# A change to a kernel

A Trainium2 kernel in raw Bass. Each change is traced through the code before it is run; then its result is given, and at the end why.

## The inputs

From the reference program:

~~~python
D_MODEL = 2048
BATCH = 1
SEQ = 256
DEPTH = 1
D_MIX = D_MODEL
D_RWKV = D_MIX // 2
RWKV_HEAD = 64
RWKV_HEADS = D_RWKV // RWKV_HEAD
D_POOL = D_MIX - D_RWKV
POOL_WINDOWS = (2, 4, 8, 16)
N_POOL_GROUPS = len(POOL_WINDOWS)
POOL_GROUP = D_POOL // N_POOL_GROUPS
DECAY_LORA = max(32, int(round(1.8 * D_RWKV ** 0.5 / 32)) * 32)
AAA_LORA = max(32, int(round(1.8 * D_RWKV ** 0.5 / 32)) * 32)
GATE_LORA = max(32, int(round(0.6 * D_RWKV ** 0.8 / 32)) * 32)
RWKV_SPLITS = (D_RWKV, 2 * D_RWKV, 3 * D_RWKV, 3 * D_RWKV + DECAY_LORA, 3 * D_RWKV + DECAY_LORA + AAA_LORA)
N_RWKV_COLS = 3 * D_RWKV + DECAY_LORA + AAA_LORA + GATE_LORA
D_IN = N_RWKV_COLS + D_POOL
D_FF = ((8 * D_MODEL // 3 + 255) // 256) * 256
CONV_WIDTH = 3
N_MOD = 6
RMS_EPS = 1e-6
GN_EPS = 64e-5
L2_EPS = 1e-12
ROPE_THETA = 500000.0
NORM_EPS = 1e-6
BLOCK = 128
MAX_POS_OFFSET = 1024
MLA_HEADS = D_MODEL // 128
MLA_NOPE = 128
MLA_ROPE = 64
MLA_V = 128
MLA_QK = MLA_NOPE + MLA_ROPE
def setup_inputs(seed=0):
    out = dict(first_inputs(seed))
    for name, value in second_inputs(seed + 1).items():
        if name != "x":
            out[name + "_2"] = value
    return out
def setup_inputs(seed=0):
    import zlib
    import numpy as np
    out = dict(_drawn_inputs(seed))
    spreads = {}
    factors = {'b_ada': 3.097,
     'w2': 2.704,
     'a0': 4.572,
     'ln_x_w': 4.393,
     'ln_x_b': 8.0,
     'pool_b': 8.0,
     'conv_b': 8.0,
     'g_pre_2': 4.044,
     'g_post_2': 5.399,
     'g_kv_2': 8.0}
    for name, (base, spread) in spreads.items():
        noise = np.random.default_rng([zlib.crc32(name.encode()), seed]).standard_normal(out[name].shape)
        drawn = base * np.exp(spread * noise) if base else spread * noise
        out[name] = jnp.asarray(drawn.astype(out[name].dtype))
    for name, factor in factors.items():
        out[name] = (out[name] * factor).astype(out[name].dtype)
    return out
~~~

## The kernel

This version passes the check below. Parts that the changes do not touch are left out, as marked.

~~~python
from contextlib import ExitStack
import concourse.bass as bass
from concourse import mybir
F32 = mybir.dt.float32
F32R = mybir.dt.float32r
I32 = mybir.dt.int32
ACT = mybir.ActivationFunctionType
ALU = mybir.AluOpType
AX = mybir.AxisListType
P = 128
T = 256
D = 2048
DT = D // P
RT = 8
CH = 64
# ... lines 16 to 33 left out
    def up(self, name, k=1):
        self.n[name] = self.n.get(name, 0) + k
        return self.n[name]
    def at(self, name):
        return self.n.get(name, 0)
# ... lines 39 to 42 left out
    first = len(keys)
    keys += [("w_out", k) for k in range(16)]
    for i in range(12):
        up = [("up", i, k) for k in range(8)] if i < 11 else []
# ... lines 47 to 82 left out
def program(nc, xT_in, consts, att_consts, params, pos, w_ada, w_in, w2, a2, g2, pool_w, w_out, w_up, w_down,
            w_ada2, w_in2, w_kvb, w_mla, w_dil, w_o, out):
    ctx = ExitStack()
    with ctx:
        ctx.enter_context(nc.sbuf_tensor("arena", [P, (229344 - 16512) // 4 - 8], F32))
        def at(name, kb, shape, dt=F32):
            return nc.alloc_sbuf_tensor_at(name, shape, dt, offset=BASE + int(kb * KB))
        def sem(name):
            return ctx.enter_context(nc.semaphore(name))
        def sems(name, n):
            return [sem(f"{name}{k}") for k in range(n)]
        W0 = 96
        xT = at("xT", 0, [P, DT, T])
# ... lines 96 to 99 left out
        AD = [at(f"ada{k}", 16 + 8 * k, [P, 2048]) for k in range(4)]
# ... lines 101 to 103 left out
        mod = at("mod", 92.5, [P, 9 * DT])
        cact = at("cact", 93.25, [P, 32])
        small = at("small", 93.5, [P, 64])
# ... lines 107 to 139 left out
        M24 = at("M24", 48, [P, 2, RT, 2, CH])
        M35 = at("M35", 56, [P, 2, RT, 2, CH])
        X = at("X", 64, [P, 2, RT, CH])
        XT = at("XT", 68, [P, 2, RT, CH])
        T1 = at("T1", 72, [P, 2, RT, CH])
# ... lines 145 to 151 stand in the diff
        rstd = at("rstd", W0 + 88, [P, T])
        hf = at("hf", W0 + 90, [P, DT, T])
        HH = at("hid_high", W0 + 32, [P, 4, T], F32R)
        HL = at("hid_low", W0 + 36, [P, 4, T], F32R)
        dacc = at("dacc", W0 + 40, [P, DT, T])
        rawu = [at(f"rawu{b}", W0 + 56 + 1.125 * b, [P, T + 2]) for b in range(4)]
# ... lines 158 to 165 stand in the diff
        BL = at("mix_low", W0 + 40, [P, 8, T], F32R)
        Y = at("Y", W0 + 48, [P, DT, T])
        CKH = at("ckv_high", W0 + 64, [P, 4, T], F32R)
        CKL = at("ckv_low", W0 + 68, [P, 4, T], F32R)
        sgl = [at(f"sgl{b}", W0 + place, [P, 2, T]) for b, place in enumerate((86, 88, 106))]
        sgz = [at(f"sgz{b}", W0 + place, [P, 2, T]) for b, place in enumerate((64, 66, 106))]
# ... lines 172 to 199 left out
        bank = [ctx.enter_context(nc.psum_tensor(f"bank{b}", [P, 512], F32)) for b in range(8)]
# ... lines 201 to 204 left out
        def pr(name, k=0, n=1):
            return par[:, PAR[name][0] + k:PAR[name][0] + k + n]
        inputs_landed = sem("inputs_landed")
        extra_landed = sem("extra_landed")
        w_landed = sems("w_landed", 4)
        a_landed = sems("a_landed", 4)
        a_free = sem("a_free")
        f_landed = sems("f_landed", 2)
        f_free = sem("f_free")
        high_done = sem("high_done")
        low_done = sem("low_done")
        unit_done = sem("unit_done")
        bank_free = sems("bank_free", 4)
# ... lines 218 to 223 stand in the diff
        raw_free = sem("raw_free")
        mix_ready = sem("mix_ready")
        sgl_free = sem("sgl_free")
        act_seq = sem("act_seq")
        dve_seq = sem("dve_seq")
        act_to_dve = sem("act_to_dve")
        dve_to_act = sem("dve_to_act")
        act_to_pe = sem("act_to_pe")
        gate_pool = sem("gate_pool")
        dve_to_pe = sem("dve_to_pe")
        k_full = sem("k_full")
        k_free = sems("k_free", 7)
        gate_pe = sem("gate_pe")
        gate_sp = sem("gate_sp")
# ... lines 238 to 244 stand in the diff
            use_of[key] = len(uses)
# ... lines 246 to 284 left out
        def _(sp):
# ... lines 286 to 300 left out
            def ada_rows(w, first):
                for s in range(4):
                    if B.at("ada") >= 4:
                        sp.wait_ge(a_free, B.at("ada") - 3)
                    dst = AD[s][:, :].rearrange("p (j n) -> p j n", j=4)
                    src = w[512 * s:512 * s + 512, first:first + 512]
                    sp.dma_start(dst, src.rearrange("(j p) n -> p j n", p=P)).then_inc(a_landed[s], 16)
                    B.up("ada")
            def ada_quarter(w, first, q):
                k = B.up("adf") - 1
                if k >= 2:
                    sp.wait_ge(f_free, k - 1)
                dst = AF[k % 2][:, :].rearrange("p (j n) -> p j n", j=4)
                src = w[512 * q:512 * q + 512, first:first + 512]
                sp.dma_start(dst, src.rearrange("(j p) n -> p j n", p=P)).then_inc(f_landed[k % 2], 16)
# ... lines 316 to 320 left out
            sp.wait_ge(a_free, 32)
# ... lines 322 to 325 left out
                load(("rkv", k), cols_of(w_in, P * k))
# ... lines 327 to 336 stand in the diff
            for k in range(2, 16):
# ... lines 338 to 344 left out
            for i in range(11):
                w, first = (w_ada, 5 * D + 512 * i) if i < 4 else (w_ada2, 512 * (i - 4))
# ... lines 347 to 349 left out
                else:
                    sp.wait_ge(gate_sp, 2)
                ada_quarter(w, first, 0)
                ups(i, (2, 3))
                ada_quarter(w, first, 1)
                ups(i, (4, 5))
                ada_quarter(w, first, 2)
                ups(i, (6, 7))
                ada_quarter(w, first, 3)
# ... lines 359 to 364 stand in the diff
                    load(("mla", half, i, "kvb"), w_kvb[:, i * 512 + half * 2048:i * 512 + half * 2048 + 512], kt=4,
# ... lines 366 to 369 left out
                    for h in range(2):
                        c = i * 384 + half * 1536 + 192 * h + P
                        sp.dma_start(dst[:, :, 64 * h:64 * h + 64],
# ... lines 373 to 382 left out
            for key in DILATED:
                if key[0] == "dv":
                    _, half, g, q = key
                    c = 5696 + 2 * 3072 + 1024 * g + 512 * half
                    load(key, w_in2[512 * q:512 * q + 512, c:c + 512], kt=4, cols=512)
                elif key[0] == "dil":
                    _, i, n = key
# ... lines 390 to 397 left out
            sp.wait_ge(gate_pe, 4)
            sp.dma_start(out.rearrange("(j p) t -> p j t", p=P), xT[:, :, :]).then_inc(out_landed, 16)
            sp.wait_ge(out_landed, 16)
        @block.gpsimd
        def _(pool):
# ... lines 403 to 415 left out
            pool.dma_start(con[:, C_BLK:C_BLK + C_ATT], att_consts).then_inc(extra_landed, 16)
# ... lines 417 to 423 stand in the diff
                    w = AF[k % 2][:, :].rearrange("p (j n) -> p j n", j=4)
                    for j in range(4):
                        c = (0 if turn < 4 else DT) + 4 * q + j
                        col = cact[:, c:c + 1]
                        if q == j == 0:
                            ins = pool.tensor_scalar(acc[:, :], w[:, j, :], col, None, ALU.mult)
                        else:
                            pool.tensor_scalar(prod2[:, :], w[:, j, :], col, None, ALU.mult).then_inc(pool_seq, 1)
                            pool.wait_ge(pool_seq, B.up("pool_seq"))
                            ins = pool.tensor_tensor(acc[:, :], prod2[:, :], acc[:, :], ALU.add)
                        if j < 3:
                            ins.then_inc(pool_seq, 1)
                            pool.wait_ge(pool_seq, B.up("pool_seq"))
                        else:
                            ins.then_inc(f_free, 1)
                            pool.wait_ge(f_free, k + 1)
                pool.memset(small[:, 56:57], 0.0).then_inc(ada_sums, 1)
        @block.tensor
        def _(pe):
# ... lines 443 to 449 left out
            def ada(*accs, n=4):
                pe.wait_ge(ada_sums, B.up("ada_sums", len(accs)))
                pe.wait_ge(ada_free, B.up("ada_free"))
                for k, acc in enumerate(accs):
                    for m in range(n):
# ... lines 455 to 460 stand in the diff
            def three(o, wh, wl, ah, al, first, last):
                pe.matmul(o, wh, ah, start=first, stop=False, skip_group_check=True)
                pe.matmul(o, wh, al, start=False, stop=False, skip_group_check=True)
                return pe.matmul(o, wl, ah, start=False, stop=last, skip_group_check=True)
# ... lines 465 to 498 left out
            def rms_sum(src, n, from_bank=None):
# ... lines 500 to 504 left out
                for j in range(n):
                    mm = pe.matmul(o[:, 0:T], cc(C_ONES), src[:, j, :], start=(j == 0), stop=(j == n - 1))
# ... lines 507 to 514 stand in the diff
            std(("lora", 2), 2, cols=32)
# ... lines 516 to 559 left out
            def block_sums(name, src):
                for k in range(4):
                    o = k_bank(name, k)
# ... lines 563 to 572 stand in the diff
            for tt in range(2):
                ts = slice(tt * P, tt * P + P)
                cts = [slice(tt * P + CH * c, tt * P + CH * c + CH) for c in range(2)]
                o = [k_bank(tt, "M1", hb) for hb in range(2)]
                for j in range(RT):
                    for n, (hb, c) in enumerate(((0, 0), (1, 1), (0, 1), (1, 0))):
                        mm = pe.matmul(o[hb][half[c], CH * j:CH * j + CH], AR[half[hb], j, tt, 0, half[c]],
# ... lines 580 to 585 stand in the diff
                        for q in range(4):
                            j = 4 * k + q
                            for n, (hb, c) in enumerate(((0, 0), (1, 1), (0, 1), (1, 0))):
                                oq = o[hb][half[c], P * q:P * q + P].rearrange("p (m n) -> p m n", m=2)
                                mm = pe.matmul(oq, lhs[half[hb], j, cts[c]], AR[half[hb], j, tt, :, half[c]],
                                               start=True, stop=True)
# ... lines 592 to 604 stand in the diff
                        for c in range(2):
                            mm = pe.matmul(o[half[c], CH * j:CH * j + CH], lhs(j, c), rhs(j, c), start=True, stop=True)
                    k_done(mm)
                for lv, n in enumerate(LEVELS[1:]):
                    for hb in range(2):
# ... lines 610 to 612 left out
                        else:
                            in_sbuf(tt, "M1", hb)
# ... lines 615 to 620 stand in the diff
                            blocks((tt, "DX", n, hb), lambda j, c: XT[half[c], hb, j, :],
# ... lines 622 to 633 stand in the diff
                for hb in range(2):
                    in_sbuf(tt, "DXT", LEVELS[-1], hb)
                for c in range(2):
# ... lines 637 to 656 left out
                    pairs(os, lambda j, hb: TOK["K"][rows, j, half[hb]], lambda j, hb: TOK["V"][rows, j, half[hb]],
# ... lines 658 to 663 stand in the diff
                        for j in range(RT):
# ... lines 665 to 682 stand in the diff
            rms_sum(sq, DT)
# ... lines 684 to 697 left out
            for i in range(12):
# ... lines 699 to 701 left out
                if i:
                    for s in range(4):
                        down(i - 1, s)
                    ada(acc2[(i - 1) % 2])
                if i < 11:
# ... lines 707 to 722 stand in the diff
                    to = (n + 1) % 3 * P
                    mm = pe.transpose(o[:, to:to + P], p[:, n * P:n * P + P], cc(C_ID))
                return mm
            for half in range(2):
                for i in range(4):
# ... lines 728 to 750 left out
                    for h in range(2):
# ... lines 752 to 754 left out
                        for os, qs, ks in pairs:
                            pe.matmul(o[:, os], qn[:, h, qs], ktn[:, h, ks], start=True, stop=False,
                                      skip_group_check=True)
                            mm = pe.matmul(o[:, os], qr[rows, qs], kpe[rows, ks], start=False, stop=True,
                                           skip_group_check=True)
# ... lines 760 to 777 left out
            for p, key in enumerate(DILATED):
# ... lines 779 to 798 left out
                if p in MIXED_AT:
# ... lines 800 to 803 left out
                    for g in range(3):
                        pe.matmul(o[:, 0:T], vd[:, g, 0, hs], PT[:, g, 0:T], start=g == 0, stop=False,
                                  skip_group_check=True)
                        mm = pe.matmul(o[:, P:T], vd[:, g, 1, hs], PT[:, g, T:T + P], start=False, stop=g == 2,
                                       skip_group_check=True)
# ... lines 809 to 814 left out
        def _(act):
            B = Book()
            def split(n):
                s = SLOT_OF[n]
                act.wait_ge(w_landed[s], LANDED[n])
                act.activation(WH[s][:, 0:WIDE[n]], ring[s][:, 0:WIDE[n]], ACT.Copy).then_inc(high_done, 1)
# ... lines 821 to 828 left out
            def xw():
# ... lines 830 to 835 stand in the diff
                act.activation(o[:, :], bank[4][:, 0:T], ACT.Sqrt, bias=eps[:, 0:1], scale=scale)\
                    .then_inc(x_free[4], 1)
            def modulate(shift):
                from_dve()
                for j in range(DT):
                    ins = act.activation(hf[:, j, :], hf[:, j, :], ACT.Identity, bias=mod[:, shift + j:shift + j + 1],
                                         scale=gs[:, j:j + 1])
                ins.then_inc(act_seq, 1)
                act.wait_ge(act_seq, B.up("act_seq"))
                act.activation(AH[:, :, :], hf[:, :, :], ACT.Copy).then_inc(act_to_dve, 1)
            act.wait_ge(inputs_landed, 64)
# ... lines 847 to 852 stand in the diff
                act.activation(raw[rb][0:rows, 16:272], bank[b][0:rows, 0:T], ACT.Copy).then_inc(bank_free[b], 1)
# ... lines 854 to 864 left out
            for j in range(RT):
# ... lines 866 to 868 left out
                act.activation(aa[:, j, :], bank[b][:, T:2 * T], ACT.Sigmoid, bias=pr("a0", j)).then_inc(x_free[b], 1)
                n += 1
            for j in range(0, RT, 2):
                xw()
                b = XB[n % 3]
                act.activation(gg[:, j:j + 2, :], bank[b][:, :], ACT.Copy).then_inc(x_free[b], 1)
# ... lines 875 to 887 left out
            act.activation(tmp1[:, :, :], kkn[:, :, :], ACT.Square).then_inc(act_to_pe, 1)
# ... lines 889 to 928 stand in the diff
# ... lines 929 to 931 left out
            rms(xT[:, :, :], 1.0 / D, sq[:, :, :])
            modulate(3 * DT)
# ... lines 934 to 936 left out
            def high(k):
                from_dve()
                act.activation(HH[:, k, :], hfu[:, :], ACT.Copy).then_inc(act_to_dve, 1)
            for i in range(12):
                for k in range(8):
# ... lines 942 to 952 left out
                    if k == 1 and i:
                        for s in range(4):
                            ahead(UNIT["down", i - 1, s] + 2)
                        if i == 11:
# ... lines 957 to 965 stand in the diff
# ... lines 966 to 968 left out
            for k in range(4):
# ... lines 970 to 975 stand in the diff
                act.activation(rsw[64 * h:64 * h + 32, :], bank[0][32:64, 0:T], ACT.Copy)
                ins = act.activation(rsw[64 * h + 32:64 * h + 64, :], bank[0][0:32, 0:T], ACT.Copy)
            ins.then_inc(bank_free[0], 1)
# ... lines 979 to 984 stand in the diff
                for i in range(4):
                    unit("mla", half, i, "kvb")
                    act.activation(ktn[:, :, :], bank[0][:, :], ACT.Copy).then_inc(bank_free[0], 1)
                    act.activation(vv[:, :, :, :], bank[7][:, :], ACT.Copy).then_inc(x_free[7], 1)
                    unit("mla", half, i, "qr")
                    act.activation(qr[:, :], bank[1][:, 0:T], ACT.Copy)
                    for r in range(0, P, 64):
                        act.activation(rsw[r:r + 32, :], bank[1][r + 32:r + 64, 0:T], ACT.Copy)
                        ins = act.activation(rsw[r + 32:r + 64, :], bank[1][r:r + 32, 0:T], ACT.Copy)
                    ins.then_inc(bank_free[1], 1)
                    unit("mla", half, i, "q0")
                    act.activation(qn[:, 0, :], bank[2][:, 0:T], ACT.Copy).then_inc(bank_free[2], 1)
                    unit("mla", half, i, "q1")
                    act.activation(qn[:, 1, :], bank[3][:, 0:T], ACT.Copy).then_inc(bank_free[3], 1)
# ... lines 999 to 1009 left out
                    for h in range(2):
                        xw()
                        act.activation(PT[:, h, :], bank[4 + h][:, 0:384], ACT.Copy).then_inc(x_free[4 + h], 1)
# ... lines 1013 to 1069 left out
            act.activation(rstf[:, :], bank[4][:, 0:T], ACT.Sqrt, bias=eps[:, 0:1], scale=1.0 / D).then_inc(x_free[4], 1)
        @block.vector
        def _(v):
            B = Book()
            f32 = lambda t: t.bitcast(F32)
            def seq(ins):
                ins.then_inc(dve_seq, 1)
                v.wait_ge(dve_seq, B.up("dve_seq"))
# ... lines 1078 to 1094 left out
            def from_act():
                v.wait_ge(act_to_dve, B.up("act_to_dve"))
            def moved(b):
# ... lines 1098 to 1121 stand in the diff
                return pr(name, k, n).unsqueeze(2).broadcast_to([P, n, T])
            def normed(o, src, r, n=DT):
                seq(v.reciprocal(r[:, :], r[:, :]))
                seq(v.tensor_tensor(o, src, r[:, :].unsqueeze(1).broadcast_to([P, n, T]), ALU.mult))
            def modulated(gain, m_scale):
                seq(v.scalar_tensor_tensor(gs[:, :], mod[:, m_scale:m_scale + DT], 1.0, pr(gain, 0, DT), ALU.add,
                                           ALU.mult))
                v.memset(small[:, 60:61], 0.0).then_inc(dve_to_act, 1)
                from_act()
# ... lines 1131 to 1146 stand in the diff
            v.memset(small[:, 61:62], 0.0).then_inc(gate_pe, 1)
# ... lines 1148 to 1160 left out
            v.scalar_tensor_tensor(tg[:, :], d, pr("mu", 25), cur, ALU.mult, ALU.add).then_inc(raw_free, 1)
            v.wait_ge(raw_free, 4)
            cur, d = shifted(2, 0, 26, 32)
            v.scalar_tensor_tensor(tg2[0:32, :], d, pr("mu", 26)[0:32], cur, ALU.mult, ALU.add).then_inc(raw_free, 1)
# ... lines 1165 to 1172 left out
            for k in range(8):
                ahead("pool", k)
                raw_tile(k % 4)
                src = raw[k % 2]
# ... lines 1177 to 1185 left out
                v.tensor_tensor(zp[:, k, 0:16], dsh[:, 0:16], src[:, 16:32], ALU.subtract).then_inc(raw_free, 1)
# ... lines 1187 to 1197 left out
            for g in range(4):
                xw()
                b = XB[g % 3]
                for m in range(2):
                    k = 2 * g + m
                    ins = v.tensor_scalar(yp[:, k, :], bank[b][:, m * T:m * T + T], pr("pool_b", k), pr("pool_s", k),
                                          ALU.add, ALU.mult)
                ins.then_inc(x_free[b], 1)
# ... lines 1206 to 1211 left out
            def act_moved(*key):
# ... lines 1213 to 1218 stand in the diff
            seq(v.memset(sm[:, :, 0:1], 0.0))
# ... lines 1220 to 1228 left out
            v.tensor_tensor(kkn[:, :, :], kkn[:, :, :], ex[:, :, :], ALU.mult).then_inc(dve_to_act, 1)
# ... lines 1230 to 1240 stand in the diff
            v.tensor_tensor(AR[:, :, :, 1, :], tiles(r), tiles(ex[:, :, :]), ALU.mult).then_inc(dve_to_act, 1)
# ... lines 1242 to 1266 left out
            for tt in range(2):
# ... lines 1268 to 1294 left out
                for c in range(2):
# ... lines 1296 to 1301 left out
                    v.tensor_tensor(stmp[:, :, :], heads(o[:, :]), S[n % 2][:, :, :], ALU.add).then_inc(f, 1)
                    act_moved(tt, "S", c)
                    v.tensor_tensor(S[(n + 1) % 2][:, :, :], stmp[:, :, :],
                                    pc[:, :, n].unsqueeze(2).broadcast_to([P, RT, CH]), ALU.mult).then_inc(dve_to_pe, 1)
# ... lines 1306 to 1325 left out
            from_act()
            seq(v.tensor_tensor(AL[:, 0:8, :], tmp2[:, :, :], f32(AH[:, 0:8, :]), ALU.subtract))
            v.tensor_tensor(AL[:, 8:16, :], yp[:, :, :], f32(AH[:, 8:16, :]), ALU.subtract).then_inc(dve_to_pe, 1)
# ... lines 1329 to 1334 stand in the diff
                v.scalar_tensor_tensor(xT[:, k, :], bank[k % 4][:, 0:T], mod[:, 2 * DT + k:2 * DT + k + 1],
                                       xT[:, k, :], ALU.mult, ALU.add).then_inc(bank_free[k % 4], 1)
# ... lines 1337 to 1340 left out
                taken(s)
# ... lines 1342 to 1348 stand in the diff
            seq(v.memset(dacc[:, :, :], 0.0))
            for b in range(2):
                seq(v.memset(rawu[b][:, 0:2], 0.0))
            def conv(i, n):
# ... lines 1353 to 1359 left out
                v.scalar_tensor_tensor(o, u[:, 0:T], pr("conv", 3 * k), o, ALU.mult, ALU.add).then_inc(raw_free, 1)
# ... lines 1361 to 1365 left out
            def low_hidden(k):
                from_act()
                ins = v.tensor_tensor(HL[:, k, :], hfu[:, :], f32(HH[:, k, :]), ALU.subtract)
                if k < 3:
                    seq(ins)
                else:
                    ins.then_inc(dve_to_pe, 1)
                    v.wait_ge(dve_to_pe, B.up("dve_to_pe"))
            for i in range(12):
                for n in range(8):
# ... lines 1376 to 1385 left out
                    if n == 1 and i:
                        for s in range(4):
                            ahead("down", i - 1, s)
                            unit("down", i - 1, s)
                            for m, o in ((0, bank[s]), (1, bank[4 + s % 2])):
                                d = dacc[:, 4 * s + 2 * m:4 * s + 2 * m + 2, :]
                                ins = v.tensor_tensor(d, o[:, :].rearrange("p (a b) -> p a b", a=2), d, ALU.add)
                                if m == 0:
                                    ins.then_inc(bank_free[s], 1)
                                    B.up(f"bank_free{s}")
                                else:
                                    ins.then_inc(x_free[4 + s % 2], 1)
                                    B.up(f"x_free{4 + s % 2}")
                        ada_take(5 * DT + 4 * (i - 1))
                        if i == 11:
                            break
            for s in range(4):
# ... lines 1403 to 1408 stand in the diff
            seq(v.tensor_tensor(xT[:, :, :], xT[:, :, :], dacc[:, :, :], ALU.add))
            v.memset(small[:, 61:62], 0.0).then_inc(dve_to_act, 1)
            moved(4)
            normed(xT[:, :, :], xT[:, :, :], rstd)
            seq(v.tensor_tensor(xT[:, :, :], xT[:, :, :], wide("norm_f", DT), ALU.mult))
# ... lines 1414 to 1420 stand in the diff
            INV, PI = 0.15915494309189535, 3.1415925
            C1, C2, C3 = 6.28125, 0.0019350051879882812, 3.019916e-07
            MAGIC = 12582912.0
            for k in range(2):
                a, ta_, tr = ang[:, k, :], tang[:, k, :], tred[:, k, :]
                seq(v.tensor_scalar(a, posf[:, :], pr("freq", 2 * k), None, ALU.mult))
# ... lines 1427 to 1532 left out
            for p, key in enumerate(DILATED):
# ... lines 1534 to 1566 left out
                elif key[0] == "dil":
                    n = key[2]
                    if n < 6:
# ... lines 1570 to 1573 left out
                        ins = rotate(dst[0:32, n // 2, :], cosD[0:32, :], sinD[0:32, :], rsw[0:32, :])
# ... lines 1575 to 1601 left out
            from_act()
            v.tensor_tensor(AL[:, :, :], Y[:, :, :], f32(AH[:, :, :]), ALU.subtract).then_inc(dve_to_pe, 1)
# ... lines 1604 to 1609 stand in the diff
            seq(v.tensor_tensor(oo[:, :, :], oo[:, :, :], along(gs[:, :]), ALU.mult))
            v.tensor_tensor(xT[:, :, :], xT[:, :, :], oo[:, :, :], ALU.add).then_inc(gate_pe, 1)
def constants():
    import numpy as np
    i = np.arange(P)
    row, col = i[:, None], i[None, :]
    same = row // CH == col // CH
# ... lines 1617 to 1632 left out
        before = near & ((col >= row) if m == 1 else True)
# ... lines 1634 to 1643 left out
    for first, sign in ((0, -1), (16, 1)):
# ... lines 1645 to 1660 left out
        b_ada=np.concatenate([columns(inputs["b_ada"]), columns(inputs["b_ada_2"])], 1),
        norm1_g=columns(inputs["norm1_g"]), mu=columns(mu), w0=columns(inputs["w0"]), a0=columns(inputs["a0"]),
# ... lines 1663 to 1683 left out
~~~

## The check

Each version is built for the chip and then run in the instruction-level simulator with its race detector on. The run must end, and the outputs must be finite and agree with the reference within bounds. A version can fail by a data race, a semaphore race, a deadlock, NaN or inf, wrong values, a read of memory that it has not written, or a refusal by the build. The simulator fills memory that was never written with NaN and refuses most reads of bytes that still belong to an earlier tile. The race detector takes semaphore waits and drains, with what follows from them, as order. Queue order serves between TensorE's matmuls and transposes, except in the row-tile case below; on another engine it does not order a compute instruction's write after an earlier compute instruction's read, whatever the distance. It also counts as data races, when nothing orders them, two engines on one PSUM bank and 32-partition quadrant, reads included; two matmuls from different row tiles of one tiling mode into one bank and quadrant; and two Pool instructions in which different Q7 cores both read or both write the same 16 partitions, the cores being counted from each operand's start partition. A wait on an engine's compute instruction covers its earlier compute instructions. Most reads of SBUF or PSUM bytes last written under another tensor's name are refused, padding included.

## Change 1, to the kernel above

~~~diff
--- before.py
+++ after.py
@@ -145,7 +145,7 @@
         U = at("U", 76, [P, 2, RT, CH])
         TOK = {w: at(f"{w}tok", W0 + 88 + 4 * k, [P, RT, P]) for k, w in enumerate("BKV")}
         Z = at("Z", W0 + 100, [P, 2, RT, CH])
-        stmp = at("stmp", W0 + 104, [P, RT, CH])
+        stmp = at("stmp", W0 + 60, [P, RT, CH])
         cmask = at("cmask", W0 + 108, [P, 15, CH])
         S = [at(f"S{g}", W0 + 56 + 2 * g, [P, RT, CH]) for g in range(2)]
         sq = at("sq", W0 + 72, [P, DT, T])
@@ -158,8 +158,9 @@
         cva = [at(f"cva{b}", W0 + 61 + b, [P, T]) for b in range(4)]
         sil = at("sil", W0 + 66, [P, T])
         hfu = at("hfu", W0 + 67, [P, T])
-        acc0 = at("acc0", W0 + 32, [P, 512])
-        acc1 = at("acc1", W0, [P, 512])
+        AG = [at(f"adg{k}", W0 + place, [P, 2048]) for k, place in enumerate((32, 56, 64))]
+        CB = [at(f"c_wide{k}", W0 + place, [P, DT, 32]) for k, place in enumerate((104, 107))]
+        ROW = [at(f"mod_row{k}", W0 + place, [P, 512]) for k, place in enumerate((106, 109))]
         acc2 = [at(f"acc2{b}", W0 + 106 + 2 * b, [P, 512]) for b in range(2)]
         prod2 = at("prod2", W0 + 70, [P, 512])
         BH = at("mix_high", W0 + 32, [P, 8, T], F32R)
@@ -218,6 +219,10 @@
         x_full = sem("x_full")
         x_free = {b: sem(f"x_free{b}") for b in (4, 5, 7)}
         ada_sums = sem("ada_sums")
+        g_landed = sems("g_landed", 3)
+        g_free = sem("g_free")
+        c_ready = sem("c_ready")
+        row_done = sem("row_done")
         pool_seq = sem("pool_seq")
         ada_full = sem("ada_full")
         ada_free = sem("ada_free")
@@ -238,7 +243,13 @@
         out_landed = sem("out_landed")
         block = ctx.enter_context(nc.Block())
         XB = (4, 5, 7)
-        N_ADA = 8 + 12 + 1 + 4
+        N_EARLY, N_FFN, N_LATE = 8 + 12, 11, 5
+        def home(t):
+            return 0 if 8 <= t < N_EARLY else 1
+        def mod_col(t):
+            if t < N_EARLY:
+                return 4 * t
+            return 7 * DT + 12 if t == N_EARLY else 8 * DT + 4 * (t - N_EARLY - 1)
         K_BANK, NK = (0, 1, 2, 3, 4, 5, 7), 7
         uses, use_of = [], {}
         def use(*key):
@@ -327,10 +338,7 @@
             sp.wait_ge(unit_done, FIRST_PART)
             for t in range(12):
                 ada_rows(w_ada, 2 * D + 512 * t)
-            ada_rows(w_ada2, 28 * P)
-            for t in range(4):
-                ada_rows(w_ada2, 2 * D + 512 * t)
-            sp.wait_ge(a_free, 4 * N_ADA)
+            sp.wait_ge(a_free, 4 * N_EARLY)
             for k in range(2):
                 load(("w_out", k), cols_of(w_out, P * k))
             sp.wait_ge(gate_sp, 1)
@@ -359,6 +367,15 @@
             downs(10)
             for k in range(4):
                 load(("kv", k), w_in2[:, 3072 + P * k:3200 + P * k])
+            sp.wait_ge(gate_sp, 3)
+            for k in range(4 * N_LATE):
+                t, q = k // 4, k % 4
+                if k >= 3:
+                    sp.wait_ge(g_free, k - 2)
+                first = 28 * P if t == 0 else 2 * D + 512 * (t - 1)
+                src = w_ada2[512 * q:512 * q + 512, first:first + 512]
+                sp.dma_start(AG[k % 3][:, :].rearrange("p (j n) -> p j n", j=4), src.rearrange("(j p) n -> p j n", p=P))\
+                    .then_inc(g_landed[k % 3], 16)
             load(("kv", 4), w_in2[:, 3584:3648], cols=64)
             for half in range(2):
                 for i in range(4):
@@ -417,7 +434,7 @@
             for turn in range(11):
                 acc = acc2[turn % 2]
                 if turn >= 2:
-                    pool.wait_ge(ada_full, 8 + 17 + turn - 1)
+                    pool.wait_ge(ada_full, N_EARLY + turn - 1)
                 for q in range(4):
                     k = 4 * turn + q
                     pool.wait_ge(f_landed[k % 2], 16 * (k // 2 + 1))
@@ -455,6 +472,29 @@
                         mm = pe.matmul(bank[6][:, n * k + m:n * k + m + 1], acc[:, m * P:m * P + P], cc(C_ONES, 1),
                                        start=True, stop=True)
                 mm.then_inc(ada_full, 1)
+            def mod_piece():
+                t, q = divmod(B.up("piece") - 1, 5)
+                late = t >= N_EARLY
+                if q == 4:
+                    pe.wait_ge(row_done, t + 1)
+                    for m in range(4):
+                        mm = pe.matmul(bank[6][:, m:m + 1], ROW[home(t)][:, m * P:m * P + P], small[:, 39:40],
+                                       start=True, stop=True)
+                    mm.then_inc(ada_full, 1)
+                    return
+                if q == 0:
+                    pe.wait_ge(ada_free, B.up("ada_free"))
+                if late:
+                    k = 4 * (t - N_EARLY) + q
+                    pe.wait_ge(g_landed[k % 3], 16 * (k // 3 + 1))
+                    w, done = AG[k % 3], g_free
+                else:
+                    pe.wait_ge(a_landed[q], 16 * (t + 1))
+                    w, done = AD[q], a_free
+                for j in range(4):
+                    mm = pe.matmul(bank[6][32 * j:32 * j + 32, :], CB[home(t)][:, 4 * q + j, :], w[:, 512 * j:512 * j + 512],
+                                   start=q == 0, stop=q == 3, skip_group_check=True)
+                mm.then_inc(done, 1)
             def begin(n, b):
                 pe.wait_ge(low_done, n + 1)
                 pe.wait_ge(bank_free[b], B.up(f"bank_free{b}"))
@@ -507,8 +547,9 @@
                 x_done(mm)
             pe.wait_ge(inputs_landed, 64)
             rms_sum(sq, DT)
-            for t in range(8):
-                ada(acc0)
+            pe.wait_ge(c_ready, 1)
+            for p in range(5 * 8):
+                mod_piece()
             pe.wait_ge(dve_to_pe, B.up("dve_to_pe"))
             std(("lora", 0), 0)
             std(("lora", 1), 1)
@@ -563,10 +604,13 @@
                     k_done(pe.matmul(o[:, :], cc(C_BLK), src[:, 2 * k:2 * k + 2, :], start=True, stop=True))
             pe.wait_ge(act_to_pe, B.up("act_to_pe"))
             block_sums("kk", tmp1)
-            for t in range(N_ADA - 8):
-                ada(acc1)
+            pe.wait_ge(c_ready, 2)
+            for p in range(5):
+                mod_piece()
             pe.wait_ge(dve_to_pe, B.up("dve_to_pe"))
             block_sums("bonus", tmp2)
+            for p in range(10):
+                mod_piece()
             pe.wait_ge(dve_to_pe, B.up("dve_to_pe"))
             state = B.at("dve_to_pe")
             half = [slice(0, CH), slice(CH, P)]
@@ -580,6 +624,7 @@
                                        Bt[half[hb], j, cts[c]], start=True, stop=True)
                         if j == RT - 1 and n > 1:
                             k_done(mm)
+                mod_piece()
                 def products(name, lhs):
                     for k in range(2):
                         o = [k_bank(tt, name, hb, k) for hb in range(2)]
@@ -592,13 +637,16 @@
                                 if q == 3 and n > 1:
                                     k_done(mm)
                 products("M24", Bt)
+                mod_piece()
                 for w, src in (("B", Bt), ("K", Kt), ("V", rkv[:, 16:24, :])):
                     for k in range(2):
                         o = k_bank(tt, "tr", w, k)
                         for q in range(4):
                             mm = pe.transpose(o[:, P * q:P * q + P], src[:, 4 * k + q, ts], cc(C_ID))
                         k_done(mm)
+                mod_piece()
                 products("M35", Kt)
+                mod_piece()
                 def blocks(key, lhs, rhs):
                     o = k_bank(*key)
                     for j in range(RT):
@@ -615,6 +663,7 @@
                             in_sbuf(tt, "M24", hb, 0)
                             in_sbuf(tt, "M24", hb, 1)
                         blocks((tt, "T1", n, hb), lambda j, c: M24[half[c], hb, j, 0, :], lambda j, c: X[half[c], hb, j, :])
+                    mod_piece()
                     for hb in range(2):
                         in_sbuf(tt, "T1", n, hb)
                         if n != LEVELS[-1]:
@@ -622,12 +671,14 @@
                                    lambda j, c: T1[half[c], hb, j, :])
                         blocks((tt, "DXT", n, hb), lambda j, c: T1[half[c], hb, j, :],
                                lambda j, c: XT[half[c], hb, j, :])
+                    mod_piece()
                 for k in range(2):
                     in_sbuf(tt, "tr", "V", k)
                 for hb in range(2):
                     for k in range(2):
                         in_sbuf(tt, "M35", hb, k)
                     blocks((tt, "ZV", hb), lambda j, c: M35[half[c], hb, j, 0, :], lambda j, c: TOK["V"][half[c], j, half[hb]])
+                mod_piece()
                 for w in "BK":
                     for k in range(2):
                         in_sbuf(tt, "tr", w, k)
@@ -658,6 +709,7 @@
                           True, False)
                     pairs(oy, lambda j, hb: TOK["V"][rows, j, half[hb]], lambda j, hb: M35[rows, hb, j, 1, :],
                           True, False)
+                    mod_piece()
                     for hb in range(2):
                         in_sbuf(tt, "Z", c, hb)
                         o = k_bank(tt, "U", c, hb)
@@ -665,18 +717,24 @@
                             mm = pe.matmul(o[rows, CH * j:CH * j + CH], XT[rows, hb, j, :], Z[rows, hb, j, :],
                                            start=True, stop=True)
                         k_done(mm)
+                    mod_piece()
                     for hb in range(2):
                         in_sbuf(tt, "U", c, hb)
                     k_done(pairs(os, lambda j, hb: TOK["B"][rows, j, half[hb]], lambda j, hb: U[rows, hb, j, :],
                                  False, True))
                     k_done(pairs(oy, lambda j, hb: U[rows, hb, j, :], lambda j, hb: M24[rows, hb, j, 1, :],
                                  False, True))
+                    if c == 0:
+                        mod_piece()
             for k in ("S", "Y"):
                 in_sbuf(1, k, 1)
             pe.wait_ge(dve_to_pe, B.up("dve_to_pe", 4))
             block_sums("mean", rkv[:, 16:24, :])
+            for p in range(4):
+                mod_piece()
             pe.wait_ge(act_to_pe, B.up("act_to_pe"))
             block_sums("var", tmp1)
+            mod_piece()
             pe.wait_ge(dve_to_pe, B.up("dve_to_pe"))
             for k in range(16):
                 std(("w_out", k), k % 4)
@@ -707,16 +765,23 @@
                     for k in range(2, 8):
                         std(("up", i, k), k % 4)
             rms_sum(sq, DT)
+            pe.wait_ge(c_ready, 3)
+            for p in range(10):
+                mod_piece()
             rms_sum(sq, DT)
+            for p in range(10):
+                mod_piece()
             pe.wait_ge(dve_to_pe, B.up("dve_to_pe"))
             for k in range(4):
                 std(("kv", k), k)
+                mod_piece()
             begin(UNIT["kv", 4], 0)
             wh, wl = w_parts(UNIT["kv", 4], 16, 64)
             for j in range(16):
                 mm = three(bank[0][0:64, 0:T], wh[:, j], wl[:, j], AH[:, j, :], AL[:, j, :], j == 0, j == 15)
             mm.then_inc(unit_done, 1)
             rms_sum(cksq, 4, 0)
+            mod_piece()
             pe.wait_ge(dve_to_pe, B.up("dve_to_pe"))
             def turn(o, p):
                 for n in range(3):
@@ -830,6 +895,20 @@
                 act.wait_ge(x_full, B.up("x_full"))
             def from_dve():
                 act.wait_ge(dve_to_act, B.up("dve_to_act"))
+            def mod_piece(k=1):
+                for _ in range(k):
+                    t, q = divmod(B.up("piece") - 1, 5)
+                    late = t >= N_EARLY
+                    if q == 3:
+                        if late:
+                            act.wait_ge(g_free, 4 * (t - N_EARLY + 1))
+                        else:
+                            act.wait_ge(a_free, 4 * (t + 1))
+                        act.activation(ROW[home(t)][:, :], bank[6][:, :], ACT.Copy).then_inc(row_done, 1)
+                    elif q == 4:
+                        act.wait_ge(ada_full, t + 1 + (N_FFN if late else 0))
+                        col = mod_col(t)
+                        act.activation(mod[:, col:col + 4], bank[6][:, 0:4], ACT.Copy).then_inc(ada_free, 1)
             def rms(src, scale, s=sq, o=rstd):
                 act.activation(s, src, ACT.Square).then_inc(act_to_pe, 1)
                 xw()
@@ -847,6 +926,7 @@
             from_dve()
             rms(xT[:, :, :], 1.0 / D, sq[:, :, :])
             act.activation(cact[:, 0:32], par[:, 0:32], ACT.Silu).then_inc(act_to_dve, 1)
+            mod_piece(5 * 8)
             modulate(0)
             def copy_raw(b, rb, rows=P):
                 act.wait_ge(raw_free, B.up("raw_free"))
@@ -889,40 +969,51 @@
             for k in range(4):
                 o, f = k_get("kk", k)
                 act.activation(ex[:, 2 * k:2 * k + 2, :], o[:, :], ACT.Sqrt).then_inc(f, 1)
+            mod_piece(5)
             from_dve()
             act.activation(ex[:, :, :], csum[:, :, :], ACT.Exp, scale=-DECAY).then_inc(act_to_dve, 1)
             from_dve()
             act.activation(ex[:, :, :], csum[:, :, :], ACT.Exp, scale=DECAY).then_inc(act_to_dve, 1)
+            mod_piece(5)
             from_dve()
             act.activation(ex[:, :, :], csum[:, :, :], ACT.Exp, scale=-DECAY).then_inc(act_to_dve, 1)
+            mod_piece(5)
             from_dve()
             for tt in range(2):
+                mod_piece(2)
                 for w in "BKV":
                     for k in range(2):
                         o, f = k_get(tt, "tr", w, k)
                         act.activation(TOK[w][:, 4 * k:4 * k + 4, :], o[:, :], ACT.Copy).then_inc(f, 1)
+                mod_piece(2)
                 for n in LEVELS[1:]:
                     for hb in range(2):
                         o, f = k_get(tt, "T1", n, hb)
                         act.activation(T1[:, hb, :, :], o[:, :], ACT.Copy).then_inc(f, 1)
+                    mod_piece(2)
                 for hb in range(2):
                     o, f = k_get(tt, "ZV", hb)
                     act.activation(Z[:, hb, :, :], o[:, :], ACT.Copy).then_inc(f, 1)
+                mod_piece()
                 for c in range(2):
                     n = 2 * tt + c
                     rows = slice(CH * c, CH * c + CH)
                     o, f = k_get(tt, "YS", c)
                     act.activation(rkv[:, 16:24, CH * n:CH * n + CH], o[:, :].rearrange("p (a b) -> p a b", a=RT),
                                    ACT.Copy).then_inc(f, 1)
+                    mod_piece()
                     for hb in range(2):
                         o, f = k_get(tt, "U", c, hb)
                         act.activation(U[rows, hb, :, :], o[rows, :], ACT.Copy).then_inc(f, 1)
+                    mod_piece(2 if c == 0 else 1)
             act.wait_ge(k_free[use_of[("mean", 3)] % NK], use_of[("mean", 3)] // NK + 1)
             act.activation(tmp1[:, :, :], kkn[:, :, :], ACT.Square).then_inc(act_to_pe, 1)
+            mod_piece(4)
             for k in range(4):
                 o, f = k_get("var", k)
                 act.activation(ex[:, 2 * k:2 * k + 2, :], o[:, :], ACT.Sqrt, bias=eps[:, 1:2], scale=1.0 / 64)\
                     .then_inc(f, 1)
+            mod_piece()
             from_dve()
             act.activation(AH[:, 0:8, :], tmp2[:, :, :], ACT.Copy)
             act.activation(AH[:, 8:16, :], yp[:, :, :], ACT.Copy).then_inc(act_to_dve, 1)
@@ -957,9 +1048,12 @@
                             break
             from_dve()
             rms(xT[:, :, :], 1.0 / D, sq[:, :, :])
+            mod_piece(10)
             from_dve()
             rms(xT[:, :, :], 1.0 / D, sq[:, :, :])
+            mod_piece(5)
             modulate(6 * DT)
+            mod_piece(5)
             from_dve()
             act.activation(sinM[:, :], ang[:, 0, :], ACT.Sin)
             act.activation(sinD[:, :], ang[:, 1, :], ACT.Sin)
@@ -970,6 +1064,7 @@
                 unit("kv", k)
                 act.activation(ckv[:, k, :], bank[k][:, 0:T], ACT.Copy)
                 act.activation(cksq[:, k, :], bank[k][:, 0:T], ACT.Square).then_inc(bank_free[k], 1)
+                mod_piece()
             unit("kv", 4)
             for h in range(2):
                 act.activation(kpe[64 * h:64 * h + 64, :], bank[0][0:64, 0:T], ACT.Copy)
@@ -979,6 +1074,7 @@
             xw()
             act.activation(rtm[:, :], bank[4][:, 0:T], ACT.Sqrt, bias=eps[:, 0:1], scale=1.0 / 512)\
                 .then_inc(x_free[4], 1)
+            mod_piece()
             from_dve()
             act.activation(CKH[:, :, :], ckv[:, :, :], ACT.Copy).then_inc(act_to_dve, 1)
             for half in range(2):
@@ -1098,24 +1194,14 @@
                 B.up(f"x_free{b}")
                 B.up("x_full")
                 v.wait_ge(x_free[b], B.at(f"x_free{b}") + 1)
-            def ada_turn(acc, c_col, col):
-                for s in range(4):
-                    v.wait_ge(a_landed[s], 16 * (B.up("ada") + 3 - s) // 4)
-                    w = AD[s][:, :].rearrange("p (j n) -> p j n", j=4)
-                    for j in range(4):
-                        c = cact[:, c_col + 4 * s + j:c_col + 4 * s + j + 1]
-                        if s == j == 0:
-                            ins = v.tensor_scalar(acc[:, :], w[:, j, :], c, None, ALU.mult)
-                        else:
-                            ins = v.scalar_tensor_tensor(acc[:, :], w[:, j, :], c, acc[:, :], ALU.mult, ALU.add)
-                        if j < 3:
-                            seq(ins)
-                    ins.then_inc(a_free, 1)
-                    v.wait_ge(a_free, B.at("ada"))
-                v.memset(small[:, 61:62], 0.0).then_inc(ada_sums, 1)
-                ada_take(col)
+            def widen_c(k, place):
+                v.tensor_copy(CB[place][:, :, :], cact[:, DT * k:DT * k + DT].unsqueeze(2).broadcast_to([P, DT, 32]))\
+                    .then_inc(c_ready, 1)
+            def with_bias(turns, col, n):
+                v.wait_ge(ada_free, turns + 1)
+                seq(v.tensor_tensor(mod[:, col:col + n], mod[:, col:col + n], pr("b_ada", col, n), ALU.add))
             def ada_take(col, n=4):
-                v.wait_ge(ada_full, B.up("ada_full"))
+                v.wait_ge(ada_full, N_EARLY + B.up("ada_full"))
                 v.tensor_tensor(mod[:, bass.ds(col, n)], bank[6][:, 0:n], par[:, bass.ds(col + PAR["b_ada"][0], n)],
                                 ALU.add).then_inc(ada_free, 1)
             def wide(name, n, k=0):
@@ -1131,16 +1217,18 @@
                 v.tensor_tensor(AL[:, :, :], hf[:, :, :], f32(AH[:, :, :]), ALU.subtract).then_inc(dve_to_pe, 1)
             seq(v.memset(eps[:, 1:4], 64e-5))
             v.memset(eps[:, 0:1], 1e-6).then_inc(dve_to_act, 1)
+            v.wait_ge(inputs_landed, 64)
+            seq(v.memset(small[:, 39:40], 0.0))
+            for k in range(4):
+                seq(v.memset(small[32 * k:32 * k + 1, 39:40], 1.0))
+            moved(4)
+            from_act()
+            widen_c(0, 1)
+            normed(hf[:, :, :], xT[:, :, :], rstd)
+            with_bias(8, 0, 2 * DT)
+            modulated("norm1_g", DT)
             for b in range(2):
                 v.memset(raw[b][:, 0:16], 0.0).then_inc(raw_free, 1)
-            v.wait_ge(inputs_landed, 64)
-            moved(4)
-            normed(hf[:, :, :], xT[:, :, :], rstd)
-            from_act()
-            for t in range(8):
-                ada_turn(acc0, 0, 4 * t)
-            v.wait_ge(ada_free, 8 + 1)
-            modulated("norm1_g", DT)
             seq(v.memset(tw[:, :], 0.0))
             seq(v.memset(ta[:, :], 0.0))
             seq(v.memset(tg2[:, :], 0.0))
@@ -1213,6 +1301,7 @@
                 n = use_of[key]
                 v.wait_ge(k_free[n % NK], n // NK + 1)
             v.wait_ge(unit_done, FIRST_PART)
+            widen_c(0, 0)
             v.tensor_tensor(kkn[:, :, :], k_, wide("k_k", 8), ALU.mult).then_inc(dve_to_act, 1)
             seq(v.memset(scanm[:, :, :], 1.0))
             sm = flat(scanm).rearrange("p (n c) -> p n c", c=CH)
@@ -1230,11 +1319,6 @@
             v.wait_ge(dve_to_act, 5)
             def tiles(t):
                 return t.rearrange("p j (a n) -> p j a n", a=2)
-            for t in range(12):
-                ada_turn(acc1, 0, 2 * DT + 4 * t)
-            ada_turn(acc1, DT, 7 * DT + 12)
-            for t in range(4):
-                ada_turn(acc1, DT, 8 * DT + 4 * t)
             from_act()
             ends = flat(ex).rearrange("p (j n c) -> p j n c", j=8, c=CH)
             seq(v.tensor_copy(pc[:, :, :], ends[:, :, :, CH - 1]))
@@ -1329,6 +1413,7 @@
             v.memset(small[:, 61:62], 0.0).then_inc(gate_pe, 1)
             v.memset(small[:, 62:63], 0.0).then_inc(gate_sp, 1)
             B.n["dve_to_pe"] = 9
+            with_bias(N_EARLY, 2 * DT, 3 * DT)
             for k in range(16):
                 ahead("w_out", k)
                 unit("w_out", k)
@@ -1342,7 +1427,6 @@
             v.memset(small[:, 61:62], 0.0).then_inc(dve_to_act, 1)
             moved(4)
             normed(hf[:, :, :], xT[:, :, :], rstd)
-            v.wait_ge(ada_free, N_ADA + 1)
             modulated("norm2_g", 4 * DT)
             v.wait_ge(dve_to_pe, B.up("dve_to_pe"))
             v.memset(small[:, 62:63], 0.0).then_inc(gate_sp, 1)
@@ -1403,6 +1487,8 @@
                 taken(s)
             for b in (4, 5):
                 v.wait_ge(x_free[b], B.at(f"x_free{b}") + 1)
+            widen_c(1, 1)
+            v.memset(small[:, 62:63], 0.0).then_inc(gate_sp, 1)
             def along(t, n=DT):
                 return t.unsqueeze(2).broadcast_to([P, n, T])
             seq(v.tensor_tensor(dacc[:, :, :], dacc[:, :, :], along(mod[:, 5 * DT:6 * DT]), ALU.mult))
@@ -1414,7 +1500,7 @@
             v.memset(small[:, 61:62], 0.0).then_inc(dve_to_act, 1)
             moved(4)
             normed(hf[:, :, :], xT[:, :, :], rstd)
-            v.wait_ge(ada_free, N_ADA + 11 + 1)
+            with_bias(N_EARLY + N_FFN + 1, 7 * DT + 12, 4)
             modulated("g_pre", 7 * DT)
             v.wait_ge(dve_to_pe, B.up("dve_to_pe"))
             seq(v.tensor_copy(posf[:, :], post[:, :]))
@@ -1604,6 +1690,7 @@
             for k in range(16):
                 ahead("w_o", k)
                 raw_tile(k % 4)
+            with_bias(N_EARLY + N_FFN + N_LATE, 8 * DT, DT)
             seq(v.tensor_tensor(gs[:, :], mod[:, 8 * DT:9 * DT], pr("g_post", 0, DT), ALU.mult))
             moved(4)
             normed(oo[:, :, :], oo[:, :, :], rstf)
~~~

### Trace

1. Hunks in order.
 - `stmp` moves from W0+104 to W0+60.
 - `acc0`/`acc1` are replaced by `AG` (W0+32, 56, 64; 8 KiB each), `CB` (W0+104, 107; 2 KiB) and `ROW` (W0+106, 109; 2 KiB).
 - New semaphores: `g_landed`, `g_free`, `c_ready`, `row_done`. New helpers: `home`, `mod_col`. `N_ADA` splits into 20, 11 and 5.
 - SP: early loads end at turn 20; 20 late loads go into `AG` after `gate_sp` 3.
 - Pool: its `ada_full` wait uses `N_EARLY`.
 - PE: `mod_piece` on bank 6 is spread through the program.
 - ACT: a matching `mod_piece` copies bank 6 to `ROW`, then to `mod`.
 - DVE: `ada_turn` goes; `widen_c`, `with_bias`, a one-hot `small[:, 39:40]`, moved `raw` memsets and a third `gate_sp` increment come in.

2. Arithmetic of one turn. Piece q multiplies `CB[...][:, 4*q+j, :]` (128 by 32) by `w[:, 512*j:512*j+512]` into partitions 32j to 32j+31. Weight row 512q+128j+p meets c column 4q+j, which matches the rearrangement "(j p) n -> p j n". Each quadrant sums over q. Does `start=q == 0` of one j wipe another? By the Trainium skill's PSUM page, the flag clears one bank over the quadrants written, so the four quadrants are independent. Piece 4 multiplies `ROW` by `small[:, 39:40]`, which is one at partitions 0, 32, 64 and 96; this adds the four quadrant rows once each. The values are right.

3. Legality. Output starts 0/32/64/96 are column tiles that the skill's TensorE page permits; K is 128 in all four, so no two row tiles share the bank. N=512 fp32 is one bank. Operands are fp32 SBUF. ACT reads PSUM and writes SBUF fp32. The one-partition memsets start at 0, 32, 64 and 96. All 32 columns of `CB` are written by the broadcast copy, so no NaN enters through it.

4. Bank 6 handshake. PE q=0 waits `ada_free`; ACT copies the bank after `a_free >= 4*(t+1)`; PE q=4 waits `row_done >= t+1`; ACT takes columns 0:4 after `ada_full`, then increments `ada_free`. The first turn waits for `ada_free` 1, whose starting increment is in left-out lines; the old `8 + 1` agrees with it. After 20 turns the value is 21, after FFN 32, at the end 37. DVE waits 9, 21, 33 and 37: `with_bias(8)`, `(20)`, `(32)`, `(36)`. Turn 20 is counted 32nd, so 33 is its increment. PE and its readers never overlap on bank 6; `K_BANK` and `XB` omit it.

5. `ada_full`. ACT waits t+1 early and t+12 late. DVE `ada_take` waits 20+1 to 20+11. Pool turn 2 waits 21. `ada_sums` is now only Pool's, and PE's count starts at zero. All agree.

6. Columns. Turns 0 to 19 fill 0..79. FFN fills 80..123. Turn 20 fills `7 * DT + 12` = 124..127. Turns 21 to 24 fill 128..143. Biases cover 0..31, 32..79, 124..127 and 128..143; FFN turns add their own. No gap and no double bias.

7. Do PE and ACT count equal pieces? PE after the first 40: 5+10, then per tt 4 + 2L + 1 + 3 + 2, then 4+1. ACT: 15, per tt 2+2+2L+1+3+2, then 5. Both are 40+4L. Sixty are needed, so L=5; `LEVELS` is left out, but doubling blocks within `CH` = 64 gives six levels, five after the first. Late: PE 10+10+4+1, ACT 10+5+5+4+1, both 25.

8. Deadlock across one tt (20 pieces, four whole turns, so q repeats). Piece 59 (q=3) follows PE's `M35`; ACT waits for it after its tr copies, which is all that PE needs of ACT there. Piece 60 follows PE's T1; ACT asks after copying T1. Pieces 64 and 65 fall around DX in level three; ACT has T1 stored already. Piece 69 follows the last DXT, and ACT's ZV copy is later. Piece 70 follows ZV. Piece 74 precedes PE's wait for Z in c=1, and piece 75 follows U, which ACT copies first. The tail 99 and 100 sits before and after var. No cycle appears.

9. The gap before tt. ACT finishes piece 50 before the third exponential, and PE runs pieces 46 to 55 only after `block_sums("bonus", tmp2)`, which waits on DVE. If DVE made `tmp2` only after the third exponential, this would lock. DVE's line producing `tmp2` is left out, so it stays an open risk.

10. Loads. SP reuses `AD[s]` after `a_free` reaches count minus 3; PE increments in the same s order. PE's waits `16 * (t + 1)` have one DMA per slot in flight. The w_out load waits `a_free` 80, the end of PE's reads. Late: load k waits `g_free >= k-2`, slot k%3, landed 16*(k//3+1). Load 19 needs `g_free` 17, the piece after `std(("kv", 0), ...)`, which needs nothing from kv 4 behind it on SP. Closed.

11. `AG` bytes. W0+32..40 held `HH`/`HL`; 56..72 held `rawu`, `cva`, `sil`, `hfu` and `prod2`. `gate_sp` 3 comes after `taken(s)` and the x_free waits, and DVE has taken `ada_full` 31, so PE and Pool are finished there. ACT writes `CKH` at W0+64 only after `g_free` 20 at kv 3; DVE's `CKL` follows `from_act`. Addresses of `ang`, `ckv` and similar are left out.

12. `CB` and `ROW` bytes. `CB[0]` (104..106) lies under the end of `hf` (90..106): it is written after `unit_done` FIRST_PART, when `hf` is consumed; `hf` is rewritten in norm2 after `ada_free` 21. `ROW[0]` (106..108) precedes `acc2[0]`: Pool's data comes after `gate_sp`, which follows ACT's piece 100. `CB[1]` and `ROW[1]` overlap `cmask` (108..111.75), used between; `home` avoids home 1 in turns 8 to 19. When `cmask` is written is left out. `CB[1]` late overlaps `acc2`, closed by DVE's `ada_full` 31; ACT's `ROW[1]` follows through `c_ready` 3, PE and `g_free`. `sgl[2]` at 106 comes after the last late turn. `ROW[1]` ends at 207 KiB, below `cmask`'s old end.

13. `stmp` at W0+60..62 follows S (56..60) without overlap. The later `raw` memsets still precede ACT's `raw_free` waits and now follow the eight turns, so a shared place would be safe. `from_act()` moved ahead of `normed` keeps its count, as ACT's Silu increment is the same one. The one-hot memsets each pass through `seq` before `c_ready`, which PE waits on. Whether column 39 of `small` is otherwise used is left out.

14. Weighing. Counts, columns, bank 6 ordering and the printed buffers all close. Open points rest on left-out lines: the place of `tmp2`, the loading of `cmask`, column 39. The riskiest new access is ACT's whole-bank read into `ROW` against PE's q=4 write; `pe.wait_ge(row_done, t + 1)` closes it. The forecast is a pass.

Verdict before the run: it passes the check (chance of passing: 69 in 100).

### Result

The version passed the check. It also gave the right result on a Trainium2 chip.

## Why change 1 passed

A near version failed with a data race:

~~~text
PsumBankConflict: PSUM bank conflict (core 0): DVE READ(bank6) and the earlier PE WRITE(bank6) both use PSUM bank 6, partitions 0-31, and nothing orders them: the earlier instruction is PE instruction #5268 and engine DVE is only synchronized with PE instructions through #5264.
Prior Instruction I-7835 :  PE Matmult out=[dt.float32@bank6_set+3:[[512, 128], [1, 1]]] in=[dt.float32@con_68_set:[[2240, 128], [1, 1]], dt.float32@acc20_145_set+384:[[512, 128], [1, 128]]] start_tensor_calc=True stop_tensor_calc=True tile_size=(128, 128) tile_position=(0, 0)  update:S[ada_full]++1
[cut]
~~~

From that version to this one:

~~~diff
--- before.py
+++ after.py
@@ -1202,5 +1202,5 @@
                 seq(v.tensor_tensor(mod[:, col:col + n], mod[:, col:col + n], pr("b_ada", col, n), ALU.add))
             def ada_take(col, n=4):
-                v.wait_ge(ada_full, B.up("ada_full"))
+                v.wait_ge(ada_full, N_EARLY + B.up("ada_full"))
                 v.tensor_tensor(mod[:, bass.ds(col, n)], bank[6][:, 0:n], par[:, bass.ds(col + PAR["b_ada"][0], n)],
                                 ALU.add).then_inc(ada_free, 1)
~~~

The place where the near version broke is the FFN turns' take from bank 6. Before the change DVE itself counted the early turns, because `ada_turn` ended in `ada_take`. Now ACT takes those 20, so DVE's `B.up("ada_full")` starts again at 1 while the semaphore already stands at 20. `v.wait_ge(ada_full, N_EARLY + B.up("ada_full"))` waits for 21 to 31, each the increment of that turn's last matmul.

Without `N_EARLY` the waits are for 1 to 11, all met beforehand. The message shows this: DVE reads bank 6 while it is synchronized with PE only through #5264, and the unordered write is #5268, column +3 from `acc20`, whose update is `S[ada_full]++1`. That is the increment the wait should have caught. The rule comes from the message and from the Trainium skill's PSUM page: two engines on one bank and quadrant must be ordered.

Elsewhere on bank 6, `row_done`, `ada_full` and `ada_free` pass the bank between PE and its readers, as in `pe.wait_ge(row_done, t + 1)` before the q = 4 matmuls. DVE's bias waits of 9, 21, 33 and 37 match the running `ada_free` count, which starts at 1.

The trace in hindsight. The forecast was right. One detail of step 1 is false, without bearing on the result: the old `N_ADA` was 8 + 12 + 1 + 4 = 25, so it splits into 20 and 5, and the 11 FFN turns were never part of it. Step 5 decided the case: it has `ada_take` waiting for "20+1 to 20+11", exactly the count that the near version lacked, though step 14 named the `ROW` handshake as riskiest. The piece counts of step 7 recount: 40+4L on both engines, 60 with L=5, and 25 late. L=5 was a guess from the left-out `LEVELS`; too few pieces would leave DVE waiting for `ada_free` 21, so the finished run supports it. Steps 9, 11, 12 and 13 also rested on left-out lines: where `tmp2` is made, late addresses, the write of `cmask`, column 39 of `small`. The pass settles these for the simulator, and the chip run gave the right result.

To carry over. When the early increments of a shared semaphore pass to another consumer, recount the remaining engine's wait targets from the semaphore's running total; a per-engine counter that restarts at 1 makes waits that are already met.
